# A change to a kernel

A Trainium2 kernel in raw Bass. Each change is traced through the code before it is run; then its result is given, and at the end why.

## The inputs

From the reference program:

~~~python
D_MODEL = 2048
BATCH = 1
SEQ = 256
DEPTH = 2
DEC_BATCH = 8
DEC_SEQ = 1
PAST_LEN = 2048
PAGE_SIZE = 128
N_EVEN = (DEPTH + 1) // 2
N_ODD = DEPTH // 2
MIX_W = D_MODEL
GLA_HEADS = 4
GLA_W = MIX_W // 2
GLA_DV = GLA_W // GLA_HEADS
GLA_KEY_W = GLA_W // 2
GLA_DK = GLA_KEY_W // GLA_HEADS
GLA_GATE_RANK = 16
GLA_GATE_TEMP = 16.0
POOL_W = MIX_W - GLA_W
POOL_WINDOWS = (2, 4, 8, 16)
POOL_GROUPS = len(POOL_WINDOWS)
POOL_GC = POOL_W // POOL_GROUPS
POOL_PAST = max(POOL_WINDOWS) - 1
EVEN_IN = 2 * GLA_KEY_W + 2 * GLA_W + GLA_GATE_RANK + POOL_W
HGRN_W = MIX_W // 2
HGRN_DK = 128
HGRN_HEADS = HGRN_W // HGRN_DK
HGRN_DV = HGRN_W // HGRN_HEADS
CONF_W = MIX_W - HGRN_W
CONV_W = 31
CONV_PAST = CONV_W - 1
ODD_IN = 4 * HGRN_W + 2 * CONF_W
D_FF = 4 * D_MODEL
LA_CHUNK = 64
EPS = 1e-6
MIN_GATE = 1e-30
kernel_name = 'hybrid_gla_pool_hgrn2_conformer_decode_step'
~~~

The reference program's inputs, by name, type and shape:

~~~text
x_prompt: float32 [1, 256, 2048]
x_sample: float32 [8, 1, 2048]
c_prompt: float32 [1, 2048]
c_sample: float32 [8, 2048]
state_gla: float32 [1, 8, 4, 128, 256]
state_pool: float32 [1, 8, 15, 1024]
state_hgrn: float32 [1, 8, 8, 128, 128]
state_conv: float32 [1, 8, 30, 1024]
w_ada: float32 [2, 2048, 12288]
b_ada: float32 [2, 12288]
norm_mix: float32 [2, 2048]
norm_mlp: float32 [2, 2048]
norm_final: float32 [2048]
ev_w_in: float32 [1, 2048, 4112]
ev_w_gate_up: float32 [1, 16, 512]
ev_b_gate: float32 [1, 512]
ev_gla_norm: float32 [1, 256]
ev_pool_w: float32 [1, 4, 256, 256]
ev_pool_scale: float32 [1, 1024]
ev_w_out: float32 [1, 2048, 2048]
od_w_in: float32 [1, 2048, 6144]
od_lb_raw: float32 [1, 1024]
od_hgrn_norm: float32 [1, 128]
od_conv_w: float32 [1, 31, 1024]
od_conv_b: float32 [1, 1024]
od_ln_g: float32 [1, 1024]
od_ln_b: float32 [1, 1024]
od_w_out: float32 [1, 2048, 2048]
mlp_w_up: float32 [2, 2048, 8192]
mlp_w_down: float32 [2, 8192, 2048]
~~~

## The kernel

This version passes the check below. Parts that the changes do not touch are left out, as marked.

~~~python
from contextlib import ExitStack
import numpy as np
import concourse.bass as bass
from concourse import mybir
F32 = mybir.dt.float32
F32R = mybir.dt.float32r
I32 = mybir.dt.int32
U8 = mybir.dt.uint8
ALU = mybir.AluOpType
ACT = mybir.ActivationFunctionType
AX = mybir.AxisListType
P = 128
D = 2048
KT = D // P
# ... lines 15 to 21 left out
NU = KT // UK
UW = UK * GC
CH = 128
# ... lines 25 to 50 left out
WIDES = 2 * QUARTERS
def ada_cols(a):
    return a + (16 if a < ADA_IN0 + 8 else 24 if a < ADA_OUT0 else 8)
def wide_at(w):
    return QUARTERS * (w // 2) + (SH1 if w % 2 else SC1)
def constants():
    s, t = np.arange(CH)[:, None], np.arange(CH)[None, :]
    masks = np.zeros((CH, LEVELS, CH), np.int32)
    for lv in range(LEVELS):
        h = 1 << lv
        masks[:, lv, :] = (s // (2 * h) == t // (2 * h)) & (s % (2 * h) < h) & (t % (2 * h) >= h)
    inv = np.zeros((P, len(WINDOWS), 16), np.float32)
    for g, w in enumerate(WINDOWS):
        inv[:, g, :] = 1.0 / np.minimum(np.arange(16) + 1, w).astype(np.float32)
    return {"ident": np.eye(P, dtype=np.float32), "masks": masks.reshape(CH, LEVELS * CH),
            "inv_count": inv.reshape(P, -1)}
CONSTS = len(VA) + len(VB) + 1
SMALL_OUTS = 9
CHUNK_GROUPS = 16
CP = 32
OPAIRS = [0, 4, 6, 8]
N1 = G0["glu"]
ORDER1 = [16, 20, 4, 5, 0, 1, 17, 21, 8, 9, 6, 7, 2, 3, 18, 22, 10, 11, 19, 23, 12, 13, 14, 15]
# ... lines 74 to 81 stand in the diff
        table[n] = min(rate, there - done)
        done += table[n]
    assert done == 8 * TILE_OPS
    return table
CONV_AT = conv_table()
N1_UNITS = 24 * NU
CONV_END = max(n for n, count in CONV_AT.items() if count)
VTURNS = [0, 6, 10, 14]
def idle(n):
    for _ in range(n):
        yield
class Count:
    def __init__(self):
        self.n = 0
    def next(self):
        self.n += 1
        return self.n
def build(nc, io, out):
    stack = ExitStack()
    with stack:
        used = [(nc.sbuf_base + 31) // 32 * 32]
        def at(name, shape, dt, offset):
            return nc.alloc_sbuf_tensor_at(name, shape, dt, offset=offset)
# ... lines 105 to 166 left out
        h_hi = at("h_hi", [P, KT, T], F32R, o_h)
# ... lines 168 to 223 left out
        split_used = sem("split_used")
# ... lines 225 to 257 left out
        amod_ready = sem("amod_ready")
# ... lines 259 to 267 left out
        mix_hi = sem("mix_hi")
        mix_ready = sem("mix_ready")
        mix_f32 = sem("mix_f32")
# ... lines 271 to 347 left out
        HEADS = [dict(layer=0, nv=8, dv=256, q=0, k=4, v=8, bufs=4, sum_banks=(2, 0), end_banks=(1, 2), o_banks=(0, 1, 2, 0),
                      turns={2: 0, 4: 1, 6: 2}, late=3, qk_groups=4, v_group=4),
                 dict(layer=1, nv=4, dv=128, q=0, k=8, v=16, bufs=4, sum_banks=(2,), end_banks=(1,), o_banks=(2, 0),
                      turns={6: 0}, late=1, qk_groups=N1 + 6, v_group=N1 + 8),
                 dict(layer=1, nv=4, dv=128, q=4, k=12, v=20, bufs=4, sum_banks=(2,), end_banks=(1,), o_banks=(2, 0),
                      turns={6: 0}, late=1, qk_groups=N1 + 14, v_group=N1 + 16)]
# ... lines 354 to 393 left out
        def _(sp):
            def half(g, p, view, col, k0, h, swap=0):
                sp.wait_ge(split_used, NU * (g - 2) + (2 * h + 2))
# ... lines 397 to 401 left out
            def ada_group(a, view, col):
                for h in range(2):
# ... lines 404 to 407 left out
                    elif isinstance(a, int) and a <= ADA_PAIRED:
# ... lines 409 to 412 left out
            def phase(count, g, view, col, k0=0, rates=None):
                for i in range(2):
                    group(g + i, i, view, col(i), k0)
                    if rates:
                        ada_group(rates[0] + i, *rates[1](i))
                with sp.Fori(0, count // 2 - 1) as j:
                    for p in range(2):
                        i = 2 * j + (2 + p)
                        group(g + i, p, view, col(i), k0)
                        if rates:
                            ada_group(rates[0] + i, *rates[1](i))
# ... lines 424 to 443 left out
            for q in range(QUARTERS):
                wide(2 * q)
                for h in range(2):
                    if q >= 2:
                        sp.wait_ge(split_used, NU * (q - 2) + (2 * h + 2))
# ... lines 449 to 453 left out
            for i in range(4, 16):
# ... lines 455 to 458 left out
                elif i > 9:
# ... lines 460 to 464 left out
                elif i <= 8:
# ... lines 466 to 473 left out
            def mlp_layer(l):
                def chunk(f, rates):
                    g = G0[f"up{l}_0"] + CHUNK_GROUPS * f
                    for b in range(2):
# ... lines 478 to 480 left out
                        if not rates or (f == FF_CHUNKS - 1 if isinstance(f, int) else False) and b:
                            of = None
                        elif isinstance(f, int) and n < 0:
# ... lines 484 to 486 left out
                        phase(8, g + 8 * b, view, col, k0, rates=of)
# ... lines 488 to 493 left out
            for i, c in enumerate(ORDER1):
                group(N1 + i, i % 2, w, c * GC, 0)
            w, g = kview(io["od_w_out"][0]), G0["out1"]
            for j in range(8):
                v, pair = divmod(j, 4)
                for h in range(2):
                    sp.wait_ge(split_used, NU * (g + j - 2) + (2 * h + 2))
# ... lines 501 to 514 left out
        def _(pool):
            steps = Count()
            def step(ins):
                ins.then_inc(pool_step, 1)
                pool.wait_ge(pool_step, steps.next())
# ... lines 520 to 532 left out
            def norm_work(r):
# ... lines 534 to 536 left out
                if r < 4:
                    pool.wait_ge(amod_ready, r)
# ... lines 539 to 588 left out
            next(sample_states)
# ... lines 590 to 625 left out
            pool.wait_ge(split_used, NU * N1)
# ... lines 627 to 637 left out
        def _(pe):
# ... lines 639 to 646 left out
            def unit(slot, u, w, p, xh, xl, ready, ends):
                for kk in range(UK):
                    ready(u, kk)
                    k = UK * u + kk
                    for m in range(MT):
                        acc = ps[:, MT * p + m, 0:T]
                        cols = slice(kk * GC + m * P, kk * GC + (m + 1) * P)
# ... lines 654 to 657 left out
                last.then_inc(split_used, 1)
            def sums(src, first, final):
                for m in range(MT):
                    last = nc.tensor.matmul(pm[:, 0, 0:T], ones[:, :], src[:, m, :], start=(first and m == 0),
                                            stop=(final and m == MT - 1), skip_group_check=True)
                return last
            def gemm(count, g, xh, xl, ready, norm=None, a0=None):
                def one(i, p, more=None):
                    def between(u):
                        if a0 is not None and u == 1:
# ... lines 668 to 670 left out
                    if a0 is not None:
# ... lines 672 to 676 left out
                with pe.Fori(0, count // 2 - (norm is not None)) as j:
                    for p in range(2):
                        one(2 * j + p, p)
                if norm is None:
# ... lines 681 to 759 left out
            def quarter_products(q, u):
# ... lines 761 to 768 left out
                for kk in range(UK):
                    k = UK * q + kk
                    if u == 0:
                        pe.wait_ge(h_ready, k + 1)
                    for m in range(MT):
                        acc = ps[:, MT * (u % 2) + m, 0:T]
                        cols = slice(kk * GC + m * P, kk * GC + (m + 1) * P)
                        nc.tensor.matmul(acc, w_hi[:, u, cols], h_hi[:, k, :], start=(kk == 0), stop=False)
                        nc.tensor.matmul(acc, w_hi[:, u, cols], h_lo[:, k, :], start=False, stop=False)
                        last = nc.tensor.matmul(acc, low[:, kk, m * P:(m + 1) * P], h_hi[:, k, :], start=False, stop=(kk == UK - 1))
                last.then_inc(split_used, 1)
            def gate_rows(q):
# ... lines 781 to 783 left out
                for k in range(UK * q, UK * q + UK):
                    cols = slice(16 * k, 16 * k + P)
                    nc.tensor.matmul(pm[:, 0, 0:T], a_hi[:, cols], h_hi[:, k, :], start=(k == 0), stop=False)
                    nc.tensor.matmul(pm[:, 0, 0:T], a_hi[:, cols], h_lo[:, k, :], start=False, stop=False)
                    last = nc.tensor.matmul(pm[:, 0, 0:T], a_lo[:, cols], h_hi[:, k, :], start=False, stop=(k == KT - 1))
# ... lines 789 to 812 left out
            def h_wait(n):
                def ready(u, kk):
                    if u < 2:
                        pe.wait_ge(h_ready, KT * n + UK * u + kk + 1)
                    elif kk == 0:
                        pe.wait_ge(h_ready, KT * n + UK * (u + 1))
                return ready
            def recurrence(q):
# ... lines 821 to 886 left out
                for jj in range(nv // 2):
# ... lines 888 to 891 left out
                    for m in range(2):
                        j = 2 * jj + m
                        h = j * P // dv
                        first, second = pm[:, hd["o_banks"][jj], m * TP:m * TP + CH], pm[:, hd["o_banks"][jj], m * TP + CH:(m + 1) * TP]
                        nc.tensor.matmul(first, vt[:, 0, j * P:(j + 1) * P], scores[:, 0, h, :], start=True, stop=True)
# ... lines 897 to 972 left out
                for g in range(4):
                    pe.wait_ge(pool_d, g + 1)
                    if g:
                        pe.wait_ge(pool_taken, g)
                    for e in range(2):
                        for c in range(2):
                            last = nc.tensor.matmul(pm[:, e, 0:T], pool_w[:, g, c, e * P:(e + 1) * P],
                                                    z[:, 32 + 2 * g + c, :], start=(c == 0), stop=(c == 1))
                    last.then_inc(pool_psum, 1)
                    yield
            mixer = mixer0()
            for i in range(4, 16):
                first, second = (2 * i - 8, 2 * i - 7) if i < 8 else (None, i)
                def beside(u):
                    if u == 0 and first is not None:
                        ada_turn(first)
                    if u == 1:
                        ada_group(second)
                    if u == 2:
                        ada_turn(second)
                    next(mixer, None)
                if first is not None:
                    ada_group(first)
# ... lines 996 to 1006 stand in the diff
            def mlp_layer(l, hw, norm_of, before_last=None):
                def chunk(f, norm, mixed):
                    g = G0[f"up{l}_0"] + CHUNK_GROUPS * f
                    a = ADA_MLP0 + 16 * f
                    def hidden(u, kk):
                        if kk:
                            return
                        pe.wait_ge(hid_ready, 8 * (FF_CHUNKS * l + f) + (2 * (u + 1) + 1))
                    gemm(8, g, h_hi, h_lo, hw, a0=a if mixed else None)
                    gemm(8, g + 8, f_hi, f_lo, hidden, norm=norm, a0=a + 8 if mixed and norm is None else None)
                with pe.Fori(0, FF_CHUNKS - 1) as f:
                    chunk(f, None, l == 0)
                if before_last:
                    before_last()
                chunk(FF_CHUNKS - 1, norm_of, l == 0)
            def conv_weights():
                pe.wait_ge(aw_in, 64)
                for j in range(8):
                    last = turn(pm[:, 2, j * TAPS:(j + 1) * TAPS], cw_rows[:, j * P:(j + 1) * P], TAPS)
                last.then_inc(cw_psum, 1)
            mlp_layer(0, h_wait(1), 2, conv_weights)
            def mixer1():
                yield from idle(24)
# ... lines 1030 to 1082 left out
                pe.wait_ge(cv_done, 3)
                ln_sums(3, (4, 5), 40)
                yield
            pe.wait_ge(conv_step, 1)
            pe.wait_ge(mod_ready, ADA_ALL)
            mixer, norms = mixer1(), norms1()
            def beside1(u):
                next(mixer, None)
                next(norms, None)
            for i in range(24):
                products(N1 + i, i % 2, h_hi, h_lo, h_wait(2), beside1)
            g = G0["out1"]
            for j in range(8):
                v = j // 4
                for u in range(NU):
                    i = u // 2
                    n = N1_UNITS + NU * j + u
                    if u % 2 == 0:
                        if j == 0:
                            pe.wait_ge(evacuated, g - 1 + i)
                        elif j <= 4:
                            pe.wait_ge(half_taken, 2 * j - 1 + i)
                        else:
# ... lines 1106 to 1116 stand in the diff
                            last = ln_sums(0, range(4 * b, 4 * b + 4), 32)
                        last.then_inc(ln_psum, 1)
                    if j == 7 and u == 2:
                        pe.wait_ge(sq_added, 8 * 3 + 1)
                        sums(sqa[:, :, :], True, False)
            pe.wait_ge(sq_ready, 8 * 3 + 7)
            sums(sq[:, 0, :, :], False, False)
            pe.wait_ge(sq_ready, 8 * 3 + 8)
            sums(sq[:, 1, :, :], False, True).then_inc(ss_done, 1)
            mlp_layer(1, h_wait(3), 4)
            for r in range(3):
                for b in range(4):
                    i = 4 * r + b
                    if r == 0:
                        pe.wait_ge(y_ready, 4 * b + 4)
                    if i >= 4:
                        pe.wait_ge(y_taken, i - 3)
                    for m in range(4):
                        k = 4 * b + m
                        if r < 2:
                            last = turn(pm[:, b, m * P:(m + 1) * P], x[:, k, r * P:(r + 1) * P], P)
                        else:
                            last = turn(pm[0:NS, b, m * P:(m + 1) * P], x[:, k, TP:T], P)
                    last.then_inc(y_psum, 1)
        @block.scalar
        def _(act):
            steps = Count()
            def step(ins):
                ins.then_inc(act_step, 1)
                act.wait_ge(act_step, steps.next())
            def hi(g, u, p):
                if u % 2 == 0:
                    act.wait_ge(raw_in[p][u // 2], 8 * (g - p) + 16)
                if not isinstance(g, int) or g:
                    act.wait_ge(split_used, NU * g + u - (NU - 1))
                nc.scalar.activation(w_hi[:, u, :], raw[:, p, u, :], ACT.Copy).then_inc(hi_ready, 1)
            def split(g, p):
                for u in range(NU):
                    hi(g, u, p)
            def hi_phase(count, g, after=None, last_next=None):
                def body(i, p, nxt):
                    if nxt is not None:
# ... lines 1159 to 1166 left out
            def square(r):
                def f(i, p):
                    act.wait_ge(x_ready, X_BASE[r] + i + 2)
                    act.wait_ge(sq_added, 8 * (r - 1) + (2 if r == 3 else 1) + i)
                    k = 2 * i
                    nc.scalar.activation(sq[:, p, :, :], x[:, bass.ds(k, 2), :], ACT.Square).then_inc(sq_ready, 1)
                return f
# ... lines 1174 to 1177 left out
            def modulate(r, l, sh):
                act.wait_ge(t8_ready, r)
                nc.scalar.activation(h_hi[:, :, TP:T], t8[:, :, :], ACT.Copy).then_inc(h8_hi, 1)
                for k in range(KT):
                    b = [i for i, (k0, n) in enumerate(BATCHES) if k0 <= k][-1]
                    act.wait_ge(hs_done, len(BATCHES) * (r - 1) + b + 1)
                    nc.scalar.activation(h_hi[:, k, 0:TP], xa[:, k, 0:TP], ACT.Identity,
                                         bias=mod[:, l, sh + k, 0:1]).then_inc(hh_ready, 1)
            def shift_quarter(q):
                act.wait_ge(q8_ready, q + 1)
                tiles = slice(UK * q, UK * q + UK)
                nc.scalar.activation(h_hi[:, tiles, TP:T], t8[:, tiles, :], ACT.Copy).then_inc(q8_hi, 1)
                for k in range(UK * q, UK * q + UK):
                    nc.scalar.activation(h_hi[:, k, 0:TP], xa[:, k, 0:TP], ACT.Identity,
                                         bias=mod[:, 0, SH1 + k, 0:1]).then_inc(hh_ready, 1)
            def hi_quarter(q, u):
                if u % 2 == 0:
                    act.wait_ge(raw_in[q % 2][u // 2], 16 * (q // 2) + 16)
                if q:
                    act.wait_ge(split_used, NU * q + u - (NU - 1))
                nc.scalar.activation(w_hi[:, u, :].rearrange("p (k n) -> p k n", n=GC), quarter_unit(raw, q % 2, u),
                                     ACT.Copy).then_inc(hi_ready, 1)
# ... lines 1200 to 1204 left out
            nc.scalar.activation(c_pad[:, :, 0:NC], ps[:, 0, 0:KT * NC].rearrange("p (k n) -> p k n", n=NC),
                                 ACT.Copy).then_inc(tr_taken, 1)
# ... lines 1207 to 1215 left out
            nc.scalar.activation(a_hi[:, 0:KT * 16], a_w[:, :, :].rearrange("p k n -> p (k n)"), ACT.Copy).then_inc(aw_hi, 1)
# ... lines 1217 to 1237 left out
            def recurrence(q):
# ... lines 1239 to 1242 left out
                def take_values(t):
                    act.wait_ge(vtr_psum, VTURNS[q] + t + 1)
                    nc.scalar.activation(vt[:, :, 2 * t * P:(2 * t + 2) * P], pm[:, 2, :].rearrange("p (c n) -> p c n", c=NCH),
                                         ACT.Copy).then_inc(vtr_ready, 1)
# ... lines 1247 to 1258 left out
                nc.scalar.activation(kdT[:, :, :], pm[:, 0:2, :], ACT.Copy).then_inc(kd_ready, 1)
# ... lines 1260 to 1263 left out
                for i, b in enumerate(hd["sum_banks"]):
                    last = nc.scalar.activation(s1[:, 512 * i:512 * (i + 1)], pm[:, b, :], ACT.Copy)
# ... lines 1266 to 1268 left out
                for jj in range(nv // 2):
                    act.wait_ge(o_psum, OPAIRS[q] + jj + 1)
                    nc.scalar.activation(z[:, zv + 2 * jj:zv + 2 * jj + 2, 0:TP],
                                         pm[:, hd["o_banks"][jj], :].rearrange("p (m t) -> p m t", m=2), ACT.Copy).then_inc(o_ready, 1)
                    yield
                def mask_keys(b):
# ... lines 1275 to 1278 left out
                    nc.scalar.activation(kmask[:, b % 2, :, :], k8[:, :, :], ACT.Copy,
                                         scale=own[0:64, b:b + 1]).then_inc(kmask_ready, 1)
                act.wait_ge(vtr_psum, VTURNS[q + 1] - 1)
                nc.scalar.activation(k8[:, :, :], pm[0:64, 1, 0:2 * DK].rearrange("p (i n) -> p i n", i=2),
                                     ACT.Copy).then_inc(vtr_ready, 1)
                act.wait_ge(vtr_psum, VTURNS[q + 1])
                act.wait_ge(s2_ready, q + 1)
                nc.scalar.activation(v8[:, :, 0:hd["dv"]], pm[0:64, 2, 0:2 * hd["dv"]].rearrange("p (i n) -> p i n", i=2),
                                     ACT.Copy).then_inc(vtr_ready, 1)
# ... lines 1288 to 1295 left out
            def mixer0():
# ... lines 1297 to 1302 left out
                nc.scalar.activation(z[:, 0:4, :], z[:, 0:4, :], ACT.Copy, scale=float(DK) ** -0.5).then_inc(q_scaled, 1)
# ... lines 1304 to 1321 left out
                act.wait_ge(tail_psum, 1)
                nc.scalar.activation(tail[0:POOL_TAIL, :].rearrange("p (a n) -> p a n", a=2), pm[0:POOL_TAIL, 1:3, :],
                                     ACT.Copy).then_inc(tail_ready, 1)
                yield
                yield
                for g in range(4):
                    act.wait_ge(pool_psum, g + 1)
                    for e in range(2):
                        j = 2 * g + e
                        last = nc.scalar.activation(z[:, 40 + j, :], pm[:, e, 0:T], ACT.Copy,
                                                    scale=vb[:, VB["ev_pool_scale"] + j:VB["ev_pool_scale"] + j + 1])
                    last.then_inc(pool_taken, 1)
                    yield
                act.wait_ge(pool_taken, 4)
                act.wait_ge(split_used, 61)
                nc.scalar.activation(h_hi[:, 0:4, :], z[:, 40:44, :], ACT.Copy).then_inc(mix_hi, 1)
                act.wait_ge(evacuated, 15)
                nc.scalar.activation(z[:, 16:22, :], z[:, 16:22, :], ACT.Silu).then_inc(silu_ready, 1)
                yield
                act.wait_ge(split_used, 62)
                nc.scalar.activation(h_hi[:, 4:8, :], z[:, 44:48, :], ACT.Copy).then_inc(mix_hi, 1)
                yield
                act.wait_ge(split_used, 63)
                act.wait_ge(mix_f32, 1)
# ... lines 1346 to 1355 stand in the diff
            act.wait_ge(mix_f32, 2)
            act.wait_ge(split_used, 64)
            nc.scalar.activation(h_hi[:, 12:16, :], z[:, 12:16, :], ACT.Copy).then_inc(mix_hi, 1)
            g1 = G0["out0"]
            hi_phase(8, g1, after=square(1), last_next=g1 + 8)
            rms(1)
            modulate(1, 0, SH2)
            def mlp_layer(l, r, after_next):
                def chunk(f, after, next_up):
                    g = G0[f"up{l}_0"] + CHUNK_GROUPS * f
                    hi_phase(8, g, last_next=g + 8)
                    hi_phase(8, g + 8, after=after, last_next=g + 16 if next_up else after_next)
                with act.Fori(0, FF_CHUNKS - 1) as f:
                    chunk(f, None, True)
                chunk(FF_CHUNKS - 1, square(r), False)
            mlp_layer(0, 2, G0["glu"])
            rms(2)
            modulate(2, 1, SH1)
            def sigmoids(q):
                zk = HEADS[q]["k"]
                nc.scalar.activation(logp[:, :, :], z[:, zk:zk + 4, :], ACT.Sigmoid)
                nc.scalar.activation(z[:, zk:zk + 4, :], z[:, zk:zk + 4, :], ACT.Sigmoid, scale=-1.0).then_inc(sig_ready, 1)
            def gates(q):
                zk = HEADS[q]["k"]
                act.wait_ge(sig_ready, q)
                for h in range(HG):
                    c = HEADS[q]["q"] + h
                    nc.scalar.activation(z[:, zk + h, :], z[:, zk + h, :], ACT.Copy, scale=oml[:, c:c + 1])
# ... lines 1384 to 1392 left out
            def mixer1():
                yield from idle(16)
                act.wait_ge(evacuated, N1 + 4)
# ... lines 1396 to 1412 left out
            def norms1():
                yield from idle(8)
                act.wait_ge(evacuated, N1 + 2)
# ... lines 1416 to 1418 left out
                act.wait_ge(evacuated, N1 + 8)
# ... lines 1420 to 1422 left out
                act.wait_ge(evacuated, N1 + 12)
# ... lines 1424 to 1446 left out
                act.wait_ge(evacuated, N1 + 16)
# ... lines 1448 to 1451 left out
                act.wait_ge(evacuated, N1 + 20)
                gb_sigmoid(3)
                yield
                yield from idle(8)
                act.preload_act_table_set("natural_log_exp_and_others")
                yield
                act.wait_ge(o_ready, OPAIRS[3])
                act.wait_ge(o8_taken, 3)
                nc.scalar.activation(z[:, 4:8, :], z[:, 20:24, :], ACT.Square).then_inc(osq_ready, 1)
                yield
                act.wait_ge(oss_psum, 7)
                nc.scalar.activation(z[:, 12:15, :], pm[:, 0:3, 0:T], ACT.Ln, bias=eps_t[:, :], scale=1.0 / 128).then_inc(ors_ready, 1)
                yield
                act.wait_ge(oss_psum, 8)
                step(nc.scalar.activation(z[:, 15, :], pm[:, 0, 0:T], ACT.Ln, bias=eps_t[:, :], scale=1.0 / 128))
                act.wait_ge(ors_ready, 7)
                nc.scalar.activation(z[:, 12:16, :], z[:, 12:16, :], ACT.Exp, scale=-0.5).then_inc(ors_ready, 1)
                yield
                act.wait_ge(evacuated, N1 + 23)
                nc.scalar.activation(z[:, 24:30, :], z[:, 24:30, :], ACT.Silu).then_inc(silu_ready, 1)
                yield
                act.wait_ge(tail_psum, 2)
                nc.scalar.activation(tail[0:CONV_TAIL, :].rearrange("p (a n) -> p a n", a=2), pm[0:CONV_TAIL, 1:3, :],
                                     ACT.Copy).then_inc(tail_ready, 1)
                yield
                act.wait_ge(mix_f32, 3)
# ... lines 1478 to 1497 stand in the diff
                yield
                for i in range(2):
                    act.wait_ge(ln_cent, i + 1)
                    nc.scalar.activation(z[:, 32 + 4 * i:36 + 4 * i, :], z[:, 40 + 4 * i:44 + 4 * i, :], ACT.Square).then_inc(ln_sq, 1)
                yield
                yield
                act.wait_ge(ln_psum, 2)
                step(nc.scalar.activation(lnv[:, :], pm[:, 0, 0:T], ACT.Ln, bias=eps_t[:, :], scale=1.0 / 1024))
                nc.scalar.activation(rstd[:, :], lnv[:, :], ACT.Exp, scale=-0.5).then_inc(ln_rstd, 1)
                yield
                for i in range(4):
                    act.wait_ge(ln_done, i + 1)
                    for j in range(2 * i, 2 * i + 2):
                        g_, b_ = VB["od_ln_g"] + j, VB["od_ln_b"] + j
                        last = nc.scalar.activation(z[:, 40 + j, :], z[:, 40 + j, :], ACT.Silu, bias=vb[:, b_:b_ + 1], scale=vb[:, g_:g_ + 1])
                    last.then_inc(cv_ready, 1)
                    act.wait_ge(cv_ready, i + 1)
                    nc.scalar.activation(h_hi[:, 8 + 2 * i:10 + 2 * i, :], z[:, 40 + 2 * i:42 + 2 * i, :], ACT.Copy).then_inc(mix_hi, 1)
                    if i % 2:
                        yield
                act.preload_act_table_set("natural_log_exp_and_others")
                yield
            def with_gains(i):
                for k in (2 * i, 2 * i + 1):
                    nc.scalar.activation(xa[:, k, 0:TP], x[:, k, 0:TP], ACT.Copy, scale=amod[:, k, 0:1])
            g4 = G0["out1"]
            tail_norm = norm_tail()
# ... lines 1525 to 1542 stand in the diff
            rms(4)
            for r in range(3):
                for b in range(4):
                    act.wait_ge(y_psum, 4 * r + b + 1)
                    rows, dst = (P, y_rows[:, r, b * 512:(b + 1) * 512]) if r < 2 else (NS, ys_rows[:, b * 512:(b + 1) * 512])
                    nc.scalar.activation(dst, pm[0:rows, b, :], ACT.Copy).then_inc(y_taken, 1)
        @block.vector
        def _(dve):
            steps = Count()
            def step(ins):
                ins.then_inc(dve_step, 1)
                dve.wait_ge(dve_step, steps.next())
            def lo(n, u, p):
                dve.wait_ge(hi_ready, NU * n + (u + 1))
                nc.vector.tensor_tensor(w_lo[:, p, u, :], raw[:, p, u, :], w_hi[:, u, :].bitcast(F32),
                                        ALU.subtract).then_inc(lo_ready, 1)
            def split(n, p):
                for u in range(NU):
                    lo(n, u, p)
            def lo_phase(count, n, evac, last_next=None, a0=None, a_at=0, ends=False):
                def body(i, p, nxt, first=False):
                    if a0 is not None:
                        ada_rows(a0 + i)
                    for u in range(NU):
                        if first and u == NU - 1:
                            evac(i, p, n + i)
                        if nxt is not None:
                            lo(nxt, u, 1 - p)
                        if a0 is not None and u == 2:
                            ada_add(a0 + i, a0 + a_at + i)
                    if not first:
# ... lines 1574 to 1580 left out
            def ada_rows(a):
                dve.wait_ge(ada_used, 2 * a + 2)
                if isinstance(a, int) and a == 0:
                    dve.wait_ge(wide_turned, WIDES)
                else:
                    dve.wait_ge(turned, a)
                nc.vector.tensor_copy(mod_rows[:, 0:GC], acc3).then_inc(rows_ready, 1)
# ... lines 1588 to 1623 left out
            def shift_quarter(q):
# ... lines 1625 to 1627 left out
                nc.vector.tensor_tensor(h_lo[:, tiles, TP:T], t8[:, tiles, :], h_hi[:, tiles, TP:T].bitcast(F32), ALU.subtract)
                for k in range(UK * q, UK * q + UK):
                    dve.wait_ge(hh_ready, k + 1)
                    nc.vector.scalar_tensor_tensor(h_lo[:, k, 0:TP], xa[:, k, 0:TP], mod[:, 0, SH1 + k, 0:1],
                                                   h_hi[:, k, 0:TP].bitcast(F32), ALU.add, ALU.subtract).then_inc(h_ready, 1)
# ... lines 1633 to 1638 left out
            def evac_quarter(q, u):
                n = NU * q + u
                dve.wait_ge(split_used, n + 1)
# ... lines 1642 to 1649 left out
            def z_evac(z0):
                def f(i, p, g):
                    dve.wait_ge(split_used, NU * g + NU)
# ... lines 1653 to 1656 left out
            def up_evac(h):
                def f(i, p, g):
                    dve.wait_ge(split_used, NU * g + NU)
# ... lines 1660 to 1670 left out
            def res_evac(r, l, gate):
                def f(i, p, g, done=None):
                    dve.wait_ge(split_used, NU * g + NU if done is None else done)
# ... lines 1674 to 1686 left out
            def gains(r, l, norm0, sc):
                nc.vector.scalar_tensor_tensor(
                    amod[:, :, :], mod[:, l, sc:sc + KT, :], 1.0,
                    va[:, norm0:norm0 + KT].unsqueeze(2).broadcast_to([P, KT, NC]), ALU.add, ALU.mult).then_inc(amod_ready, 1)
                dve.wait_ge(amod_ready, r)
            def modulate_tiles(r, l, sh):
# ... lines 1693 to 1696 left out
                def low(k):
                    dve.wait_ge(hh_ready, KT * r + k + 1)
                    nc.vector.scalar_tensor_tensor(h_lo[:, k, 0:TP], xa[:, k, 0:TP], mod[:, l, sh + k, 0:1],
                                                   h_hi[:, k, 0:TP].bitcast(F32), ALU.add, ALU.subtract).then_inc(h_ready, 1)
# ... lines 1701 to 1708 left out
                nc.vector.tensor_tensor(h_lo[:, :, TP:T], t8[:, :, :], h_hi[:, :, TP:T].bitcast(F32), ALU.subtract)
# ... lines 1710 to 1877 left out
            def mix_low(n, batches, tiles=4):
                for i, (dst, src) in enumerate(batches):
                    dve.wait_ge(mix_hi, n + i + 1)
                    nc.vector.tensor_tensor(h_lo[:, dst:dst + tiles, :], z[:, src:src + tiles, :],
                                            h_hi[:, dst:dst + tiles, :].bitcast(F32), ALU.subtract).then_inc(mix_ready, 1)
            def mixer0():
# ... lines 1884 to 1920 left out
                last.then_inc(past_taken, 1)
                yield
                yield
                yield
                dve.wait_ge(ors_ready, 2)
                gn = VB["ev_gla_norm"]
                for m in range(2):
                    o_ = z[:, 8 + m:16:2, :]
                    last = nc.vector.scalar_tensor_tensor(o_, o_, vb[:, gn + m:gn + m + 1], logp[:, :, :], ALU.mult, ALU.mult)
                step(last)
                yield
                yield from idle(6)
                mix_low(0, [(0, 40)])
                yield
                dve.wait_ge(silu_ready, 1)
                nc.vector.tensor_tensor(z[:, 8:14, :], z[:, 8:14, :], z[:, 16:22, :], ALU.mult).then_inc(mix_f32, 1)
                mix_low(1, [(4, 44)])
                yield
                dve.wait_ge(mix_f32, 1)
                mix_low(2, [(8, 8)])
                yield
            mixer = mixer0()
            z_at = [0, 2, 4, 6, 8, 10, 12, 14, 24, 26, 28, 30, 16, 18, 20, 22]
# ... lines 1944 to 1956 stand in the diff
                    if u == 1:
# ... lines 1958 to 1964 stand in the diff
            dve.wait_ge(silu_ready, 2)
            nc.vector.tensor_tensor(z[:, 14:16, :], z[:, 14:16, :], z[:, 22:24, :], ALU.mult).then_inc(mix_f32, 1)
            dve.wait_ge(mix_f32, 2)
            mix_low(3, [(12, 12)])
            n1 = G0["out0"]
            dve.wait_ge(mod_ready, ADA_OUT0)
            gains(1, 0, VA["norm_mlp"], SC2)
            lo_phase(8, n1, res_evac(0, 0, G1), last_next=n1 + 8, a0=ADA_OUT0, a_at=8, ends=True)
            dve.wait_ge(mod_ready, ADA_MLP0)
            modulate_tiles(1, 0, SH2)
            def mlp_layer(l, r0, after_next, before_last=None):
                def chunk(f, mixed, after):
                    g = G0[f"up{l}_0"] + CHUNK_GROUPS * f
                    a = ADA_MLP0 + 16 * f
                    lo_phase(8, g, up_evac(8 * (FF_CHUNKS * l + f)), last_next=g + 8, a0=a if mixed else None, a_at=16)
                    lo_phase(8, g + 8, res_evac(r0 + 8 * f, l, G2), last_next=after,
                             a0=a + 8 if mixed and not isinstance(f, int) else None, a_at=16, ends=isinstance(f, int) and after is not None)
                with dve.Fori(0, FF_CHUNKS - 1) as f:
                    chunk(f, l == 0, G0[f"up{l}_0"] + CHUNK_GROUPS * f + 16)
                if before_last:
                    before_last()
                chunk(FF_CHUNKS - 1, l == 0, after_next)
            def layer1_first():
# ... lines 1988 to 1994 left out
            def conv():
                for j in range(8):
# ... lines 1997 to 2001 left out
                    for shift in range(TAPS):
# ... lines 2003 to 2008 left out
                        elif shift == 1:
# ... lines 2010 to 2065 left out
                yield
                yield from recurrence(2)
                yield
            def norms1():
                for n in range(N1_UNITS):
                    if 8 <= n < 16:
                        conv_past(n - 8)
                    if n in CONV_IN:
                        conv_input(CONV_IN.index(n))
                    if n - 1 in CONV_IN:
                        conv_new(CONV_IN.index(n - 1))
                    if n == 50:
                        gate_floors(2)
                    if n == 52:
                        log_decays(2)
                    if n == 63:
                        head_norms(0)
                    if n == 93:
                        head_norms(1)
                    if n == 94:
                        dve.wait_ge(silu_ready, 3)
                        nc.vector.tensor_tensor(z[:, 16:22, :], z[:, 16:22, :], z[:, 24:30, :], ALU.mult).then_inc(mix_f32, 1)
                    if n == 95:
                        mix_low(4, [(0, 16)])
# ... lines 2090 to 2105 stand in the diff
                dve.wait_ge(ln_mean, 1)
                dve.wait_ge(conv_step, 1 + 8 * TILE_OPS)
                dve.wait_ge(cv_done, 4)
                for i in range(2):
                    cvz = z[:, 40 + 4 * i:44 + 4 * i, :]
                    nc.vector.tensor_tensor(cvz, cvz, mean[:, :].unsqueeze(1).broadcast_to([P, 4, T]), ALU.subtract).then_inc(ln_cent, 1)
                yield
                yield
                yield
                dve.wait_ge(ln_rstd, 1)
                dve.wait_ge(ln_cent, 2)
                for i in range(4):
                    cvz = z[:, 40 + 2 * i:42 + 2 * i, :]
# ... lines 2119 to 2125 stand in the diff
            whole_evac = res_evac(40, 1, G1)
            def evac_first(i):
                p, k = i % 2, 2 * i
                dve.wait_ge(split_used, NU * n4 + 2 * i + 2)
                dve.wait_ge(x_ready, 40 + 1)
                if i:
                    dve.wait_ge(half_taken, i)
                step(nc.vector.tensor_tensor(g8[:, :, :], bank2(p)[:, :, TP:T], mod[:, 1, G1 + k:G1 + k + 2, 1:NC], ALU.mult))
                for m in range(MT):
                    nc.vector.scalar_tensor_tensor(x[:, k + m, 0:TP], ps[:, MT * p + m, 0:TP], mod[:, 1, G1 + k + m, 0:1],
                                                   x[:, k + m, 0:TP], ALU.mult, ALU.add)
                nc.vector.tensor_tensor(x[:, k:k + 2, TP:T], x[:, k:k + 2, TP:T], g8[:, :, :], ALU.add).then_inc(half_taken, 1)
            def evac_second(i):
                dve.wait_ge(half_taken, 8)
                whole_evac(i, i % 2, n4, NU * (n4 + 4) + 2 * i + 2)
            def add_squares(i):
                dve.wait_ge(sq_ready, 8 * 3 + i + 1)
                dve.wait_ge(sq_added, 8 * 2 + 3 + i)
                nc.vector.tensor_tensor(sqa[:, :, :], sqa[:, :, :], sq[:, i % 2, :, :], ALU.add).then_inc(sq_added, 1)
            tail_norm = norm_tail()
            for j in range(4):
                for u in range(NU):
                    n = N1_UNITS + NU * j + u
                    lo(n4 + j + 1, u, (j + 1) % 2)
                    if u % 2:
                        evac_first(2 * j + u // 2)
                    if n == N1_UNITS:
                        dve.wait_ge(mod_ready, ADA_ALL)
                        gains(3, 1, VA["norm_mlp"] + KT, SC2)
                        dve.wait_ge(ss_done, 8 + 2)
                        for m in range(MT):
# ... lines 2157 to 2163 stand in the diff
            for j in range(4, 8):
                for u in range(NU):
                    i = 2 * (j - 4) + u // 2
                    if i == 7 and u % 2:
                        evac_second(i)
                    lo(n4 + j + 1, u, (j + 1) % 2)
                    if u % 2 == 0 and 1 <= i <= 6:
                        add_squares(i - 1)
                    if u % 2 and i < 7:
                        evac_second(i)
            modulate_tiles(3, 1, SH2)
            mlp_layer(1, 48, None)
            dve.wait_ge(rstd_ready, 5)
            for k in range(KT):
                c = VA["norm_final"] + k
                nc.vector.scalar_tensor_tensor(x[:, k, :], x[:, k, :], va[:, c:c + 1], rstd[:, :], ALU.mult, ALU.mult).then_inc(y_ready, 1)
INPUTS = ["x_prompt", "x_sample", "c_prompt", "c_sample", "state_gla", "state_pool", "state_hgrn", "state_conv",
          "w_ada", "b_ada", "norm_mix", "norm_mlp", "norm_final", "ev_w_in", "ev_w_gate_up", "ev_b_gate",
          "ev_gla_norm", "ev_pool_w", "ev_pool_scale", "ev_w_out", "od_w_in", "od_lb_raw", "od_hgrn_norm",
          "od_conv_w", "od_conv_b", "od_ln_g", "od_ln_b", "od_w_out", "mlp_w_up", "mlp_w_down"]
OUTPUTS = [("y_prompt", (1, 256, 2048)), ("y_sample", (8, 1, 2048)),
           ("new_gla_prompt", (1, 1, 4, 128, 256)), ("new_pool_prompt", (1, 1, 15, 1024)),
           ("new_hgrn_prompt", (1, 1, 8, 128, 128)), ("new_conv_prompt", (1, 1, 30, 1024)),
# ... lines 2187 to 2202 left out
~~~

## The check

Each version is built for the chip and then run in the instruction-level simulator with its race detector on. The run must end, and the outputs must be finite and agree with the reference within bounds. A version can fail by a data race, a semaphore race, a deadlock, NaN or inf, wrong values, a read of memory that it has not written, or a refusal by the build. The simulator fills memory that was never written with NaN and refuses most reads of bytes that still belong to an earlier tile.

## Change 1, to the kernel above

~~~diff
--- before.py
+++ after.py
@@ -74,8 +74,9 @@
 CONV_IN = (9, 34, 66, 81)
 TILE_OPS = TAPS + 1
 def conv_table():
-    rates = {n: 5 for n in range(11, 24)} | {18: 3, 20: 3} | {n: 2 for n in range(24, 66)} | {n: 4 for n in range(40, 46)} \
-        | {n: 3 for n in range(66, 96)} | {n: 5 for n in range(71, 80)} | {n: 4 for n in range(96, 112)}
+    rates = {n: 5 for n in range(11, 18)} | {n: 3 for n in range(18, 24)} | {n: 1 for n in range(24, 38)} \
+        | {38: 4, 39: 4} | {n: 6 for n in range(40, 46)} | {n: 2 for n in range(46, 71)} | {n: 6 for n in range(71, 79)} \
+        | {n: 3 for n in range(79, 96)} | {n: 4 for n in range(96, 112)}
     table, done = {}, 0
     for n, rate in rates.items():
         there = 2 * TILE_OPS * sum(n > at for at in CONV_IN)
@@ -996,11 +997,14 @@
                 products(i, i % 2, h_hi, h_lo, h_wait(0), beside)
             def mix_wait(n):
                 def ready(u, kk):
-                    if n == 0 or u < 2:
+                    if n == 0:
                         if kk == 0:
-                            pe.wait_ge(mix_ready, 4 * n + u + 1)
+                            pe.wait_ge(mix_ready, u + 1)
+                    elif u == 0:
+                        if kk == 0:
+                            pe.wait_ge(mix_ready, 5)
                     elif kk % 2 == 0:
-                        pe.wait_ge(mix_ready, 2 * u + 3 + kk // 2)
+                        pe.wait_ge(mix_ready, 2 * u + 4 + kk // 2)
                 return ready
             pe.wait_ge(pool_taken, 4)
             gemm(8, G0["out0"], h_hi, h_lo, mix_wait(0), norm=1, a0=ADA_OUT0)
@@ -1106,11 +1110,11 @@
                             pe.wait_ge(evacuated, g + 2 * j - 9 + i)
                     pe.wait_ge(lo_ready, NU * (g + j) + u + 1)
                     unit(u, 2 * v + u % 2, j % 2, i, h_hi, h_lo, mix_wait(1), (2 * v, 2 * v + 1))
-                    if n == CONV_END:
+                    if n == CONV_END + 2:
                         pe.wait_ge(conv_step, 1 + 8 * TILE_OPS)
                         pe.wait_ge(cv_done, 4)
                         ln_sums(3, (6, 7), 40).then_inc(ln_psum, 1)
-                    if n == CONV_END + 2:
+                    if n == CONV_END + 5:
                         pe.wait_ge(ors_ready, 8)
                         for b in range(2):
                             pe.wait_ge(ln_sq, b + 1)
@@ -1346,10 +1350,13 @@
                 nc.scalar.activation(h_hi[:, 8:12, :], z[:, 8:12, :], ACT.Copy).then_inc(mix_hi, 1)
                 yield
             mixer = mixer0()
-            for i in range(3, 16):
+            for u in range(NU):
+                hi(4, u, 0)
+                next(mixer, None)
+            for i in range(4, 16):
                 for u in range(NU):
+                    next(mixer, None)
                     hi(i + 1, u, 1 - i % 2)
-                    next(mixer, None)
             act.wait_ge(evacuated, 16)
             nc.scalar.activation(z[:, 22:24, :], z[:, 22:24, :], ACT.Silu).then_inc(silu_ready, 1)
             act.preload_act_table_set("natural_log_exp_and_others")
@@ -1478,20 +1485,24 @@
                 act.wait_ge(split_used, NU * (N1 + 23) + 1)
                 nc.scalar.activation(h_hi[:, 0:4, :], z[:, 16:20, :], ACT.Copy).then_inc(mix_hi, 1)
                 yield
+                act.wait_ge(split_used, NU * (N1 + 23) + 2)
+                nc.scalar.activation(h_hi[:, 4:6, :], z[:, 20:22, :], ACT.Copy).then_inc(mix_hi, 1)
+                yield
             mixer, norms = mixer1(), norms1()
             for i, c in enumerate(ORDER1):
                 for u in range(NU):
-                    hi(N1 + i + 1, u, 1 - i % 2)
+                    next(mixer, None)
                     if u == NU - 1:
                         act.wait_ge(split_used, NU * (N1 + i) + NU)
                         nc.scalar.activation(z[:, 2 * c:2 * c + 2, :], bank2(i % 2), ACT.Copy).then_inc(evacuated, 1)
+                    hi(N1 + i + 1, u, 1 - i % 2)
                     next(norms, None)
-                    next(mixer, None)
+            next(norms, None)
             act.wait_ge(evacuated, N1 + 24)
             nc.scalar.activation(z[:, 30:32, :], z[:, 30:32, :], ACT.Silu).then_inc(silu_ready, 1)
+            act.wait_ge(mix_f32, 4)
+            nc.scalar.activation(h_hi[:, 6:8, :], z[:, 22:24, :], ACT.Copy).then_inc(mix_hi, 1)
             act.preload_act_table_set("natural_log_exp_and_others")
-            act.wait_ge(mix_f32, 4)
-            nc.scalar.activation(h_hi[:, 4:8, :], z[:, 20:24, :], ACT.Copy).then_inc(mix_hi, 1)
             def norm_tail():
                 act.wait_ge(ln_psum, 1)
                 nc.scalar.activation(mean[:, :], pm[:, 3, 0:T], ACT.Copy, scale=1.0 / 1024).then_inc(ln_mean, 1)
@@ -1525,18 +1536,22 @@
             for j in range(4):
                 for u in range(NU):
                     hi(g4 + j + 1, u, (j + 1) % 2)
-                    if CONV_END < N1_UNITS + NU * j + u:
+                    if CONV_END + 1 < N1_UNITS + NU * j + u:
                         next(tail_norm, None)
             for _ in tail_norm:
                 pass
+            act.wait_ge(amod_ready, 3)
             for j in range(4, 8):
                 for u in range(NU):
+                    i = 2 * (j - 4) + u // 2
+                    if i == 7 and u % 2:
+                        square(3)(i, i % 2)
                     hi(g4 + j + 1, u, (j + 1) % 2)
-                    if u % 2:
-                        i = 2 * (j - 4) + u // 2
+                    if u % 2 and i < 7:
                         square(3)(i, i % 2)
-                        act.wait_ge(amod_ready, 3)
-                        with_gains(i)
+                    if u % 2 == 0 and i:
+                        with_gains(i - 1)
+            with_gains(7)
             rms(3)
             modulate(3, 1, SH2)
             mlp_layer(1, 4, None)
@@ -1944,13 +1959,16 @@
             for u in range(NU):
                 evac_quarter(3, u)
                 lo(4, u, 0)
+                if u == NU - 1:
+                    ada_rows(0)
                 next(mixer, None)
             for i in range(4, 16):
                 p = i % 2
                 first, second = (2 * i - 8, 2 * i - 7) if i < 8 else (None, i)
-                if first is not None:
+                if first:
                     ada_rows(first)
                 for u in range(NU):
+                    next(mixer, None)
                     lo(i + 1, u, 1 - p)
                     if u == 0 and first is not None:
                         ada_add(first, ada_cols(first))
@@ -1958,7 +1976,6 @@
                         ada_rows(second)
                     if u == 2:
                         ada_add(second, ada_cols(second))
-                    next(mixer, None)
                 if i == 13:
                     dve.wait_ge(small_out, 16)
                 z_evac(z_at[i] - 2 * i)(i, p, i)
@@ -2090,16 +2107,17 @@
                     for _ in range(CONV_AT.get(n, 0)):
                         next(taps, None)
                     yield
+                mix_low(5, [(4, 20)], 2)
                 dve.wait_ge(silu_ready, 4)
                 nc.vector.tensor_tensor(z[:, 22:24, :], z[:, 22:24, :], z[:, 30:32, :], ALU.mult).then_inc(mix_f32, 1)
                 dve.wait_ge(mix_f32, 4)
-                mix_low(5, [(4, 20)])
+                mix_low(6, [(6, 22)], 2)
             taps = conv()
             mixer, norms = mixer1(), norms1()
             for i in range(24):
                 for u in range(NU):
+                    next(mixer, None)
                     lo(N1 + i + 1, u, 1 - i % 2)
-                    next(mixer, None)
                     next(norms, None)
             next(norms, None)
             def norm_tail():
@@ -2119,7 +2137,7 @@
                     nc.vector.tensor_tensor(cvz, cvz, rstd[:, :].unsqueeze(1).broadcast_to([P, 2, T]), ALU.mult).then_inc(ln_done, 1)
                 yield
                 for i in range(4):
-                    mix_low(6 + i, [(8 + 2 * i, 40 + 2 * i)], 2)
+                    mix_low(7 + i, [(8 + 2 * i, 40 + 2 * i)], 2)
                     if i % 2:
                         yield
             n4 = G0["out1"]
@@ -2157,7 +2175,7 @@
                             nc.vector.memset(sqa[:, m, :], 0.0).then_inc(sq_added, 1)
                     for _ in range(CONV_AT.get(n, 0)):
                         next(taps)
-                    if n > CONV_END:
+                    if n > CONV_END + 1:
                         next(tail_norm, None)
             for _ in tail_norm:
                 pass
~~~

### Trace

1. Hunks, in order.
 - `conv_table`: new per-slot rates.
 - PE `mix_wait`: layer 1 thresholds on `mix_ready`.
 - PE out1 loop: `ln_sums` moved from `CONV_END`, `CONV_END + 2` to `+2`, `+5` (pm banks 3, 0).
 - ACT layer 0: `next(mixer)` before `hi` from i=4.
 - ACT norms1: new copy of tiles 4:6. ACT layer 1 loop: mixer first, evacuation before `hi`. Copy of 6:8 after `mix_f32` 4.
 - ACT tail: starts one slot later; squares and `with_gains` rearranged.
 - DVE: `ada_rows(0)` earlier, mixer before `lo` in both layers, `mix_low` renumbered, tail one slot later.

2. Conv table, with TILE_OPS = 32 and 64 operations per CONV_IN entry. Slots 11–17 give 35, 18–23 give 53, then one each reaches 64 at n=34. Slots 35–37 give 67, 38–39 give 75, 40–45 give 111, and twos reach the cap 128 at n=54. Slots 67–70 give 136, 71–78 give 184, then 187, 190, 192 (cap) at 81. Slots 82–95 give 234, and fours give 254 at 100 and 256 at 101. `assert done == 8 * TILE_OPS` holds and CONV_END = 101. The old table gives 233 at 95 and also ends at 101.

3. Does `conv_input(1)` at n=34, issued before that slot's last operation of pair 0, overwrite live data? In the old table 191 operations were done at n=81, so `conv_input(3)` already ran ahead of unfinished pair 2 operations. That suggests adjacent pairs can coexist, but does not settle it. The buffer lines are left out. Pair 0 now ends at 34 instead of 25, pair 1 at 54 instead of 60, pair 2 at 81 instead of 82. A PE wait on the first `cv_done` is also left out; this is residual risk.

4. Layer 1 mix counts. Layer 0 ends with `mix_hi` 4 and `mix_ready` 4. ACT then raises `mix_hi` to 5 (tiles 0:4), 6 (4:6), 7 (6:8), and 8–11 for pairs from tile 8. DVE's `mix_low(4)`, `(5)`, `(6)`, `(7 + i)` wait for 5, 6, 7, 8+i. PE waits 5 for u=0; `2 * u + 4 + kk // 2` gives 6, 7 for u=1, 8, 9 for u=2, 10, 11 for u=3. Every threshold covers exactly the two tiles read. For n=0, `u + 1` equals the old value.

5. Do the new h_hi writes overtake PE reads? Tiles 4–7 were read by unit 1 of group 23. The 4:6 copy waits `split_used, NU * (N1 + 23) + 2`. The 6:8 copy runs later on ACT, after that wait and `evacuated, N1 + 24`. Its source z[22:24] is multiplied under `mix_f32` 4, awaited just before; z[20:22] is covered by `mix_f32` 3.

6. Is the extra ACT step consumed? norms1 gained one yield, and `next(norms, None)` after the loop supplies one more call. At the end DVE waits `mix_hi` 6, which ACT raises without waiting for DVE's later work; then `silu_ready` 4, `mix_f32` 4 and `mix_hi` 7 alternate without a cycle.

7. Can mixer-before-split deadlock? DVE slot n+1 needs `lo` n, hence ACT `hi` n, which now follows ACT mixer n. Previously DVE mixer n+1 needed `hi` n+1, which also followed ACT mixer n. So between the two mixers the permitted dependence (up to the same n) is unchanged. `hi` n waits for PE unit n, whose `lo` came four slots earlier.

8. Two asymmetric cases are an ACT mixer waiting on DVE norms of the same slot, or on an evacuation of the same u=3 slot. The printed one, `evacuated, N1 + 4` after `idle(16)`, is met at n=16, after group 3 was evacuated at n=15. The rest of `mixer1` is left out. ACT norms still follow evacuation, so the printed N1+8, N1+12 and similar waits gain no new obstacle. Moving `hi` behind evacuation at u=3 is harmless: both wait for the same last unit of group i.

9. Layer 0: mixer calls remain 4 + 48 = 52 on ACT. In the tail, `split_used` 61, 62, 63 require PE units 0, 1, 2 of group 15, whose `lo` were made in iteration 14. DVE's `mix_f32` 1 comes before any `hi` it would need, given aligned mixer slots. PE's turn at u=2 needs `ada_rows(15)` at DVE u=1, which needs `hi(16,1)` and only unit 1. No cycle shows.

10. `ada_rows(0)` now precedes DVE mixer slot (3,3). It waits `ada_used` 2 and `wide_turned` WIDES. PE issues `ada_group(0)` before its own first mixer call and before `products(4)`, so the printed PE order does not make it depend on that mixer step. `if first:` skips only the repeat of 0; `ada_add` still uses `is not None`.

11. Norm tail. PE computes the mean sum after unit 103 and the variance sum after 106. ACT calls the tail from n=103: mean, then squares at 104, an empty step, `ln_psum` 2 at 106. ACT's `hi` at 106 precedes that wait, and PE's unit 106 needs `lo` from DVE slot 102. DVE centres at 103 and waits `ln_rstd` at 106. PE's `ln_sq` 2 was raised at 104. The drain loops finish both tails before j=4, whose first PE unit needs `mix_ready` 8. No circular wait.

12. Squares at j≥4. ACT `square(7)` now precedes `hi` at (7,3), and waits for `evac_second(7)`, which DVE already issues before its `lo` there. That needs PE's last unit; PE's earlier `sq_added, 25` needs `add_squares(5)` at DVE (7,0), which needs `square(5)` at (6,3). `with_gains(i - 1)` follows `square(i - 1)` on ACT, whose `x_ready` wait covers x, and `amod_ready` 3 is raised back at n=96. `with_gains(7)` closes the set, so all 16 xa tiles are written before `modulate`.

13. The printed counts agree on all three engines and no new operand changes engine or memory. The riskiest new access is the early overwrite of h_hi tiles 4:6, closed by `act.wait_ge(split_used, NU * (N1 + 23) + 2)`. What remains is a possible deadlock in left-out mixer or conv waits. The forecast is a pass.

Verdict before the run: it passes the check (chance of passing: 77 in 100).

### Result

The version passed the check. It also gave the right result on a Trainium2 chip.

## Why change 1 passed

A near version deadlocked:

~~~text
DeadlockException: Deadlock detected!
simulate(): machine quiescent with 44 timeline(s) still parked — deadlock:
  core 0 I-10169: parked on SemWait { wait: SyncWait { sync_type: semaphore, id: 157, ant_name: Some("mix_ready"), wait_mode: sem_ge_imm, wait_value: Some(6), wait_reg: None }, receive_overhead_ns: 29 }
  core 0 I-1018
~~~

From that version to this one:

~~~diff
--- before.py
+++ after.py
@@ -1498,4 +1498,5 @@
                     hi(N1 + i + 1, u, 1 - i % 2)
                     next(norms, None)
+            next(norms, None)
             act.wait_ge(evacuated, N1 + 24)
             nc.scalar.activation(z[:, 30:32, :], z[:, 30:32, :], ACT.Silu).then_inc(silu_ready, 1)
~~~

The easiest place to break is the end of the ACT `norms1()` generator. The change adds a copy of `h_hi[:, 4:6, :]` and one more `yield`. The loop calls the generator 24 × 4 = 96 times, and the added `next(norms, None)` is call 97. Some of the generator's yields are left out; the near version's run indicates that 96 calls do not reach the copy.

That version differs only by lacking this line. `mix_hi` then likely stays at 5. DVE's `mix_low(5, [(4, 20)], 2)` waits for 6 and stands before the multiply that raises `mix_f32` to 4. ACT waits on `mix_f32, 4` before the 6:8 copy, the next increment of `mix_hi`. The two wait on each other, and `mix_ready` stays at 5. PE's unit u=1 with kk=0 waits for 2·1 + 4 + 0 = 6, exactly the parked wait in the message. The ACT and DVE waits are inferred, as the visible message names only `mix_ready`.

The rule comes from the code: an instruction behind a `yield` is emitted only when the generator is advanced that far. With call 97, `mix_hi` and `mix_ready` go 5, 6, 7 and match PE's thresholds.

The trace in hindsight. The forecast was right. Step 6 decided it: the "one more call" after the loop consumes the added yield, and without it DVE would not get `mix_hi` 6. Step 4's thresholds recount as 5; 6, 7; 8, 9; 10, 11, and step 2's table recounts to 256 at slot 101. Step 4 has one slip, which is harmless: the threshold 5 for u=0 covers four tiles, 0:4, and only the later thresholds cover two. Step 13 ranks the early overwrite of tiles 4:6 as the riskiest access; the near version shows that the missing call was the sharper risk. Steps 3, 7, 8 and 9 rested partly on left-out mixer and conv lines. The result settles their doubts for this program: the simulator found no race or deadlock, and the chip gave the right result.

To carry over. When a change adds a `yield` to a generator that is interleaved by a fixed number of `next` calls, count calls against segments, and check that the last segment is emitted ahead of any wait on its own engine that depends on the count it raises.
